# A change to a kernel

A Trainium2 kernel in raw Bass. Each change is traced through the code before it is run; then its result is given, and at the end why.

## The inputs

From the reference program:

~~~python
D_MODEL = 2048
BATCH = 1
SEQ = 256
DEPTH = 1
HG_HEADS = 8
HG_KDIM = 128
HG_VDIM = 128
HG_QF = HG_HEADS * HG_KDIM
HG_WIDTH = HG_HEADS * HG_VDIM
HG_CHUNK = 64
AT_HEADS = 16
AT_KV_HEADS = 2
AT_HEAD_DIM = 64
AT_GROUP = AT_HEADS // AT_KV_HEADS
AT_WIDTH = AT_HEADS * AT_HEAD_DIM
AT_KV_WIDTH = AT_KV_HEADS * AT_HEAD_DIM
WINDOW = 128
BLOCK = 128
D_FF = 4 * D_MODEL
EPS = 1e-6
SPLIT_SIZES = (HG_QF, HG_QF, HG_WIDTH, HG_WIDTH, AT_WIDTH, AT_KV_WIDTH, AT_KV_WIDTH, D_MODEL, D_MODEL)
D_IN = sum(SPLIT_SIZES)
N_DIFF_HEADS = 8
DIFF_QK_DIM = 64
DIFF_V_DIM = 2 * DIFF_QK_DIM
N_DSA_HEADS = 8
DSA_HEAD_DIM = 128
N_IDX_HEADS = 16
IDX_DIM = 64
INDEX_TOPK = 256
D_FF_2 = ((8 * D_MODEL // 3 + 255) // 256) * 256
ROPE_THETA = 500000.0
ROPE_FRACTION = 4
Q_BLOCK = 128
ADA_CHUNKS = 6
RMS_EPS = 1e-6
DIFF_Q = N_DIFF_HEADS * 2 * DIFF_QK_DIM
DIFF_K = N_DIFF_HEADS * 2 * DIFF_QK_DIM
DIFF_V = N_DIFF_HEADS * DIFF_V_DIM
DSA_Q = N_DSA_HEADS * DSA_HEAD_DIM
IDX_K = IDX_DIM
def setup_inputs(seed=0):
    out = dict(first_inputs(seed))
    for name, value in second_inputs(seed + 1).items():
        if name != "x":
            out[name + "_2"] = value
    return out
def setup_inputs(seed=0):
    import zlib
    import numpy as np
    out = dict(_drawn_inputs(seed))
    spreads = {}
    factors = {'q_norm': 3.48,
     'k_norm': 3.366,
     'sinks': 6.792,
     'g_attn_pre_2': 3.259,
     'g_attn_post_2': 4.676,
     'g_ffn_pre_2': 3.479,
     'g_ffn_post_2': 4.841,
     'lambda_q1_2': 64.0,
     'lambda_k1_2': 200.0,
     'lambda_q2_2': 4.103,
     'g_diff_sub_2': 5.543}
    for name, (base, spread) in spreads.items():
        noise = np.random.default_rng([zlib.crc32(name.encode()), seed]).standard_normal(out[name].shape)
        drawn = base * np.exp(spread * noise) if base else spread * noise
        out[name] = __import__('jax').numpy.asarray(drawn.astype(out[name].dtype))
    for name, factor in factors.items():
        out[name] = (out[name] * factor).astype(out[name].dtype)
    return out
~~~

## The kernel

This version passes the check below. Parts that the changes do not touch are left out, as marked.

~~~python
from contextlib import ExitStack
import numpy as np
import concourse.bass as bass
from concourse import mybir
F32 = mybir.dt.float32
F32R = mybir.dt.float32r
I32 = mybir.dt.int32
ACT = mybir.ActivationFunctionType
ALU = mybir.AluOpType
AX = mybir.AxisListType
P = 128
T = 256
# ... lines 13 to 18 left out
SC = 3 * P
QT = (slice(0, P), slice(P, SC))
KEYS = (P, T)
Z_HQ, Z_HF, Z_HI, Z_HG, Z_AQ, Z_AK, Z_AV, Z_AK_RAW, Z_MIX = 0, 8, 16, 24, 32, 40, 42, 43, 32
Z_DQ, Z_DK, Z_DV, Z_SQ, Z_SK, Z_SV, Z_IQ, Z_IKW, Z_IK, Z_FF2 = 0, 8, 16, 24, 32, 33, 34, 42, 43, 32
# ... lines 24 to 29 left out
    def __init__(self, before, steps, wide=None):
# ... lines 31 to 68 left out
ADA_FOLDED, ADA_OUT, ADA_BACK, ADA_CLOSED = ({at_half + later: m for m, at_half in enumerate(ADA_FOLDS_AT)}
# ... lines 70 to 74 left out
def build(nc, x, norm_mix, w_in, lb_logits, hg_norm, q_norm, k_norm, sinks, w_hg_out, w_at_out,
# ... lines 76 to 84 left out
    with ctx:
# ... lines 86 to 176 left out
        tok = at("tok", [P, 2, 2, P], F32, 172)
# ... lines 178 to 184 left out
        pt1 = at("pt1", [P, 4, 3 * P], F32, 112)
        vt1 = at("vt1", [P, 2, P], F32, 118)
# ... lines 187 to 196 left out
        ps = ctx.enter_context(nc.psum_tensor("ps", [P, 8, 512], F32))
        sems = {}
        def sem(name):
            if name not in sems:
                sems[name] = ctx.enter_context(nc.semaphore(name))
            return sems[name]
# ... lines 203 to 217 left out
        def _(sp):
            slots = raw[:].rearrange("p s (k n) -> p s k n", k=KT_PANEL)
            def load(p, slot, parts):
                sp.wait_ge(wl_ready, 2 * p + 2)
                for n, (c0, width, src) in enumerate(parts):
# ... lines 223 to 229 left out
            def small(dst, src, signal=small_loaded):
                loads[signal] += 1
                sp.dma_start(dst, src).then_inc(signal, 16)
            def small_arrays():
# ... lines 234 to 242 left out
                for i, v in enumerate((lambda_q1_2, lambda_k1_2, lambda_q2_2, lambda_k2_2)):
# ... lines 244 to 266 left out
            for q in range(4):
                for i, w in enumerate((whg, wat)):
# ... lines 269 to 295 left out
            for i, (lay, k0) in enumerate(((L8A, 2), (L8B, 0))):
# ... lines 297 to 317 left out
            for s in range(4):
                for k in range(3):
                    load(tail + 24 + 3 * s + k, (3 * s + k) % 4,
                         [(0, 512, wd2[:, 32 + 4 * k:36 + 4 * k, 512 * s:512 * s + 512])])
            for q in range(4):
                sp.wait_ge(sem("row_updated"), 8 + q + 1)
                sp.dma_start(out[0, 0:P, 512 * q:512 * q + 512], x_back[:, 0, 512 * q:512 * q + 512]
                             ).then_inc(sem("out_stored"), 16)
            sp.wait_ge(sem("out_stored"), 128)
        def feat(i):
            return cols[:, i:i + 1]
        R_OUT, R_A, R_MIXED, R_F, R_FF = range(5)
        FILL_MIX, FILL_MIXED, FILL_FFN, FILL_A, FILL_ATT, FILL_F = range(6)
        pair_norms = ([(Z_AQ + 2 * j, 0, 2 * j, qgain) for j in range(4)]
                      + [(Z_AK, 0, 8, feat(C_KN))] + [(Z_HI + 2 * j, 1, 2 * j, feat(C_HG)) for j in range(4)]
                      + [(Z_DV + 2 * j, 1, 2 * j, gdiff) for j in range(4)])
        PN_Q, PN_HG, PN_DIFF = range(0, 4), range(4, 9), range(9, 13)
        PN_SETS = [PN_Q, PN_HG, PN_DIFF]
        ropes = ([(Z_IQ + 2 * j, 2, 0) for j in range(4)] + [(Z_SK, 1, 1), (Z_IK, 1, 0)]
                 + [(Z_SQ + 2 * j, 2, 1) for j in range(4)] + [(2 * j, 2, 0) for j in range(8)])
        ROPE_AT = dict(zip((20, 22, 28, 29, 30, 31, 36, 38, 44, 46, 51, 53, 58, 59, 66, 68, 74, 75), range(18)))
        ROLL_AT = dict(zip((18, 20, 26, 27, 28, 29, 34, 36, 42, 44, 49, 51, 56, 57, 64, 66, 72, 73), range(18)))
        def roll_rows(w):
            n, heads = (8, (0, 64)) if w == 0 else (16, (0,))
            return [(h + a, h + n - a, n) for h in heads for a in (0, n)]
        def half(m):
            return slice(64 * (m % 2), 64 * (m % 2) + 64)
        def vsems(name):
            return {s: sem(f"{name}_{s}") for s in (
                "scored", "masked", "peaked", "maxed", "expd", "weighted", "turned", "pt_ready", "mixed", "out_hi")}
# ... lines 348 to 353 stand in the diff
        DSA_UNITS = {60 + 3 * u: u for u in range(4)}
        DIFF_UNITS = {76 + 2 * u: u for u in range(8)}
        SECOND_HALVES = 88
        def narrow_tile(i, n):
            return (Z_SQ, Z_SQ + 4, Z_DQ, Z_DQ + 4, Z_DK, Z_DK + 4)[i] + n
        def bank(t, n):
            return 4 * (t % 2) + n
        @block.tensor
        def _(pe):
            def step(p, dp, t, dt, tiles, rhs, panels=4, split=None, after={}):
                pe.wait_ge(tile_summed, 4 * (t + dt) + 4)
                last = len(tiles) - 1
                for h in range(2 * panels):
                    slot = (2 * p + h) % WH_SLOTS
                    if split is not None:
                        pe.wait_ge(split[0], split[1] + 2 * h + 2)
                    pe.wait_ge(wl_ready, 2 * (p + dp) + h + 9)
                    for n, (c0, m) in enumerate(tiles):
                        b = bank(t, n)
                        for kk in range(2):
                            k = 2 * h + kk
                            w0 = 512 * kk + c0
                            nc.tensor.matmul(ps[0:m, b, :], wh[:, slot, w0:w0 + m], rhs(n, k), start=k == 0, stop=False)
                        for kk in range(2):
                            k = 2 * h + kk
                            w0 = 512 * kk + c0
                            mm = nc.tensor.matmul(ps[0:m, b, 0:T], wl[:, slot, w0:w0 + m], rhs(n, k)[:, 0:T],
                                                  start=False, stop=k == 4 * panels - 1)
                        if h == 2 * panels - 1 and n < last:
                            mm.then_inc(tile_done, 1 if n < last - 1 else 4 - last)
# ... lines 384 to 457 left out
            def pair_sums(ns, b, part=None):
                for n in part or ns:
# ... lines 460 to 466 left out
            def pair_spreads(ns, banks, part=None):
                pe.wait_ge(sem("set_inverted"), PN_SETS.index(ns) + 1)
                for i, n in enumerate(ns):
                    if part is not None and n not in part:
# ... lines 471 to 497 left out
            for j in range(4):
                first_turn(j)
            step(0, 0, 0, 0, FULL, from_hs, split=(sem("hs_lo"), 0),
                 after=dict([(h, first_turn_after(4 + h)) for h in range(4)] + [(5, vectors_turn)]))
            pe.wait_ge(sem("hs_lo"), ND)
            pe.wait_ge(sem("cols_ready"), 3)
            step(4, 0, 1, 0, FULL, from_hs)
            def normed_part(k, c0):
                return hs[:, k, c0:c0 + P]
            for s in range(2, 4):
                step(4 * s, 0, s, 0, FULL, from_hs)
            for d in range(2):
                pe.wait_ge(tile_summed, 20 + 4 * d)
                across(d, 16 + 4 * d, 4, 4 * d, normed_part)
            for s in range(6, 10):
                if s < 8:
                    pe.wait_ge(sem("v_ready"), 2 * s - 10)
                step(4 * s, 0, s - 2, 0, FULL, from_hs)
            def query_sums():
                pe.wait_ge(tile_summed, 4 * 9 + 4)
                pair_sums(PN_Q, 4)
            step(40, 0, 8, 0, FULL[:2], from_hs, after={3: query_sums})
            def hg_turn(h):
                e = h % 4
                pe.wait_ge(sem("hg_prepared"), 4 * h + 4)
                if h == 0:
                    pe.wait_ge(sem("pair_normed"), 4)
                else:
                    pe.wait_ge(sem("hg_tok"), h)
                    pe.wait_ge(sem("hg_att"), h)
# ... lines 528 to 548 stand in the diff
            def hg_out(h):
                pe.wait_ge(sem("hg_att"), h + 1)
                pe.wait_ge(sem("hg_state"), 3 * (h + 1))
                if h:
                    pe.wait_ge(sem("hg_out"), h)
                o = ps[:, 7, 0:T]
                for i in range(2):
                    nc.tensor.matmul(o[:, i * P:(i + 1) * P], z[:, Z_HI + h, i * P:(i + 1) * P], att[:, h % 2, i * P:(i + 1) * P],
                                     start=True, stop=False)
                    for c in range(max(1, 2 * i), 2 * i + 2):
                        mm = nc.tensor.matmul(o[:, 64 * c:64 * c + 64], st[:, h % 2, c - 1, :],
                                              ec[:, h % 4, 64 * c:64 * c + 64], start=False, stop=c == 2 * i + 1)
                mm.then_inc(sem("hg_mixed"), 1)
            def keys_double():
                pe.wait_ge(sem("masks_loaded"), 48)
                pe.wait_ge(sem("hg_tok"), 8)
                for h in range(2):
                    mm = nc.tensor.matmul(ps[:, 4, h * T:(h + 1) * T], dup[:, h, :], z[:, Z_AK_RAW, :],
                                          start=True, stop=True)
                mm.then_inc(sem("keys_doubled"), 1)
            def values_turn():
                pe.wait_ge(sem("hg_out"), 8)
                for kt in range(2):
                    mm = nc.tensor.transpose(ps[:, 7, kt * P:(kt + 1) * P], z[:, Z_AV, kt * P:(kt + 1) * P], ident[:])
                mm.then_inc(sem("v_turned"), 1)
            def swa_scores(u):
                g, heads = unit_heads(u)
                pe.wait_ge(sem("pair_normed"), 9)
                if u:
                    pe.wait_ge(SWA["masked"], 2 * u)
                for j, m in enumerate(heads):
                    for qt in range(2):
                        mm = nc.tensor.matmul(ps[:, 4 + j, QT[qt]],
                                              z[half(m), Z_AQ + 2 * g + m // 2, qt * P:(qt + 1) * P],
                                              z[half(m), Z_AK + g // 2, 0:KEYS[qt]], start=True, stop=True)
                    mm.then_inc(SWA["scored"], 1)
            def swa_turn(u):
                pe.wait_ge(SWA["weighted"], 4 * (u + 1))
                if u:
                    pe.wait_ge(sem("swa_out_lo"), u)
                for j in range(2):
                    for i in range(3):
                        mm = nc.tensor.transpose(ps[:, 6 + j, i * P:(i + 1) * P],
                                                 smw1[:, u % 4, j, i * P:(i + 1) * P], ident[:])
                    mm.then_inc(SWA["turned"], 1)
            def swa_mix(u):
# ... lines 595 to 608 stand in the diff
                    pair_spreads(PN_Q, (4, 5, 6, 7))
                h, later = (n - 2) // 2, n % 2
                if later and 1 <= h <= 8:
                    hg_out(h - 1)
                if 0 <= h < 8:
                    if later:
                        hg_states(h)
                    else:
                        hg_turn(h)
                if n == 20:
                    keys_double()
                if n in (21, 22, 23):
                    pair_sums(PN_HG, 5, part=PN_HG[2 * n - 42:2 * n - 40])
                if n == 24:
                    values_turn()
                if n == 25:
                    pe.wait_ge(sem("v_ready"), 5)
                    pair_spreads(PN_HG, (4, 5, 6, 7), part=PN_HG[:4])
                if n == 26:
                    pair_spreads(PN_HG, (4, 5, 6, 7), part=PN_HG[4:])
                if n % 2 == 0 and (n - 28) // 2 in UNITS:
                    swa_scores((n - 28) // 2)
                if n % 2 == 0 and (n - 34) // 2 in UNITS:
                    swa_turn((n - 34) // 2)
                if n % 2 == 1 and (n - 35) // 2 in UNITS:
                    swa_mix((n - 35) // 2)
            def heads_of_first_after(n):
                return lambda: heads_of_first(n)
            for s in range(8):
                if s < 2:
# ... lines 639 to 674 left out
                across(18 + d, L4.panel + 4 * d, 4, (4, 6, 0, 2)[d], mixed_part,
                       split=(sem("hs_lo"), ND * FILL_MIXED) if d == 0 else None,
                       after={2: out_turn_after(d - 1) if d else mixed_turn_after(3)})
            def ffn_chunk(c):
                t = LF1.step + 4 * c
                for s in range(4):
                    if s < 2:
                        pe.wait_ge(across_summed, 8 * c + 4 + 4 * s)
                    if (c, s) == (0, 0):
                        pe.wait_ge(sem("hs_lo"), ND * FILL_FFN + 8)
                    if (c, s) == (0, 1):
                        pe.wait_ge(sem("rooted"), 1)
                    step(LF1.panel + 4 * s, 32 * c, t + s, 0, FULL, from_hs,
                         split=(sem("hs_lo"), ND * FILL_FFN) if (c, s) == (0, 0) else None,
                         after={1: out_turn_after(3), 4: factors_across} if (c, s) == (0, 0) else {})
                pe.wait_ge(tile_summed, 4 * (t + 4) + 4)
                for d in range(4):
                    if d == 2:
                        pe.wait_ge(tile_summed, 4 * (t + 4) + 8)
                    across(22 + 4 * c + d, LF1.panel + 32 * c + 16 + 4 * d, 4, (4, 6, 0, 2)[d], ff_part,
                           split=(sem("ff_lo"), 16 * c) if d == 0 else None, apart=4 if (c, d) == (3, 3) else 0)
            for c in range(4):
                ffn_chunk(c)
            rows_turns(0)
            def index_prepare():
                pe.wait_ge(tile_summed, 4 * L8B.step + 8)
                nc.tensor.matmul(ps[:, 7, 0:T], dup[0:64, 0, :], z[0:64, Z_IKW, :], start=True, stop=True
                                 ).then_inc(sem("keys_doubled"), 1)
                for kt in range(2):
                    nc.tensor.transpose(ps[:, 6, kt * P:(kt + 1) * P], z[:, Z_SV, kt * P:(kt + 1) * P], ident[:])
# ... lines 705 to 722 stand in the diff
                    pe.wait_ge(sem("rope_done"), 10)
                else:
                    pe.wait_ge(DSA["masked"], 2 * u)
                for j in range(2):
                    for qt in range(2):
                        mm = nc.tensor.matmul(ps[:, 4 + j, QT[qt]], z[:, Z_SQ + 2 * u + j, qt * P:(qt + 1) * P],
                                              z[:, Z_SK, 0:KEYS[qt]], start=True, stop=True)
                    mm.then_inc(DSA["scored"], 1)
            def dsa_turn(u):
                pe.wait_ge(DSA["weighted"], 4 * (u + 1))
                if u:
                    pe.wait_ge(DSA["out_hi"], u)
                for j in range(2):
                    for i in range(3):
                        mm = nc.tensor.transpose(ps[:, 6 + j, i * P:(i + 1) * P],
                                                 smw1[:, u % 4, j, i * P:(i + 1) * P], ident[:])
                    mm.then_inc(DSA["turned"], 1)
            def mix(dst, v, w):
                nc.tensor.matmul(dst[:, 0:P], v[:, 0, :], w[:, 0:P], start=True, stop=True)
                nc.tensor.matmul(dst[:, P:T], v[:, 0, :], w[:, P:2 * P], start=True, stop=False)
                return nc.tensor.matmul(dst[:, P:T], v[:, 1, :], w[:, 2 * P:3 * P], start=False, stop=True)
            def dsa_mix(u):
                pe.wait_ge(DSA["pt_ready"], 2 * (u + 1))
                for j in range(2):
                    mix(ps[:, 6, j * T:(j + 1) * T], vts, pt1[:, 2 * (u % 2) + j, :]).then_inc(DSA["mixed"], 1)
            def diff_scores(u):
                pe.wait_ge(sem("rope_done"), 16 if u < 4 else 18)
                if u:
                    pe.wait_ge(DIFF["masked"], 2 * u)
                for j in range(2):
                    for qt in range(2):
                        mm = nc.tensor.matmul(ps[:, 4 + j, QT[qt]], z[half(j), Z_DQ + u, qt * P:(qt + 1) * P],
                                              z[half(j), Z_DK + u, 0:KEYS[qt]], start=True, stop=True)
                    mm.then_inc(DIFF["scored"], 1)
            def diff_turn(u):
                pe.wait_ge(DIFF["weighted"], 4 * (u + 1))
                if u:
                    pe.wait_ge(DIFF["pt_ready"], u)
                else:
                    pe.wait_ge(DSA["out_hi"], 4)
                for i in range(3):
                    mm = nc.tensor.transpose(ps[:, 6, i * P:(i + 1) * P], smw1[:, u % 4, 0, i * P:(i + 1) * P],
                                             ident[:])
                mm.then_inc(DIFF["turned"], 1)
            def diff_mix(u):
                pe.wait_ge(DIFF["pt_ready"], u + 1)
                pe.wait_ge(sem("v_ready"), 9 if u < 4 else 11)
                if u:
                    pe.wait_ge(DIFF["out_hi"], u)
                mix(ps[:, 7, 0:T], vtd[:, :, u, :], pt1[:, u % 2, :]).then_inc(DIFF["mixed"], 1)
# ... lines 773 to 780 stand in the diff
                    dsa_turn(DSA_UNITS[n - 6])
                if n - 7 in DSA_UNITS:
                    dsa_mix(DSA_UNITS[n - 7])
                if n in DIFF_UNITS:
                    diff_scores(DIFF_UNITS[n])
                if n - 6 in DIFF_UNITS:
                    diff_turn(DIFF_UNITS[n - 6])
                if n - 7 in DIFF_UNITS:
                    diff_mix(DIFF_UNITS[n - 7])
                if n == 94:
                    pe.wait_ge(DIFF["masked"], 16)
                    pair_sums(PN_DIFF, 4, part=PN_DIFF[0:2])
                if n == 97:
                    pair_sums(PN_DIFF, 4, part=PN_DIFF[2:3])
                if n == 98:
                    pair_sums(PN_DIFF, 4, part=PN_DIFF[3:4])
                if n == 100:
                    pe.wait_ge(sem("spread_loaded"), 3)
                    pair_spreads(PN_DIFF, (5, 6, 7, 4))
            pe.wait_ge(across_summed, 36)
            step(L7.panel, 0, L7.step, 0, FULL, from_hs, split=(sem("hs_lo"), ND * FILL_A),
                 after={h: turn_after(0, 3 + h) for h in range(5)})
            step(L7.panel + 4, 0, L7.step + 1, 0, FULL, from_hs)
            step(L7.panel + 8, 0, L7.step + 2, 0, FULL[:2] + [(2 * P, 80)], from_hs)
            def narrow_step(i):
                p = L7N.panel + 4 * i
                if i == 0:
                    pe.wait_ge(tile_summed, 4 * L8B.step + 4)
                for h in range(8):
                    slot = (2 * p + h) % WH_SLOTS
                    pe.wait_ge(wl_ready, 2 * p + h + 9)
                    for n, (c0, m) in enumerate(FULL):
# ... lines 813 to 857 left out
            for c in range(3):
# ... lines 859 to 861 left out
                for s in range(steps):
# ... lines 863 to 869 left out
                    first = (c, s) == (0, 0)
                    step(up + 4 * s, 0, t + s, 0, FULL, from_hs, split=(sem("hs_lo"), ND * FILL_F) if first else None,
                         after={h: turn_after(1, 3 + h) for h in range(5)} if first else {})
# ... lines 873 to 879 left out
        def _(act):
# ... lines 881 to 912 left out
            def copy_halves(t, dt, p_end, dp, widths=(P, P, P, P)):
                last = len(widths) - 1
                for n, m in enumerate(widths):
# ... lines 916 to 957 left out
            def rows_out(a, p_end, b, dst, d):
                for r in range(2):
# ... lines 960 to 963 left out
                    nc.scalar.activation(dst[:, r, 512 * d:512 * d + 512], ps[:, b + r, :], ACT.Copy
# ... lines 965 to 1060 left out
            for s in range(6, 11):
                for h in range(8):
# ... lines 1063 to 1076 left out
                    if (s, h) == (8, 1):
                        act.wait_ge(sem("trig_made"), 6)
                        for part, cols_ in spread_in:
                            act.dma_start(part[:], k_spread[:, cols_]).then_inc(sem("spread_in"), 16)
# ... lines 1081 to 1083 left out
                    if (s, h) == (9, 4):
                        act.wait_ge(sem("spread_in"), 32)
                        for part, cols_ in spread_in:
                            nc.scalar.activation(spread[:, cols_], part[:], ACT.Copy
# ... lines 1088 to 1097 left out
            def hg_token(h):
# ... lines 1099 to 1101 left out
                nc.scalar.activation(tok[:, h % 2, :, :], ps[:, 4, 0:T].rearrange("p (a c) -> p a c", a=2),
# ... lines 1103 to 1105 left out
            def swa_exps(u):
                act.wait_ge(SWA["maxed"], u + 1)
                for j in range(2):
                    for qt in range(2):
                        p = smw1[:, u % 4, j, QT[qt]]
                        i = 2 * j + qt
                        nc.scalar.activation(p, p, ACT.Exp, bias=nmx4[:, u % 4, i:i + 1],
                                             accum_out=su4[:, u % 4, i:i + 1]).then_inc(SWA["expd"], 1)
                nc.scalar.activation(es4[:, u % 4, :], es4[:, u % 4, :], ACT.Exp).then_inc(SWA["expd"], 1)
            def swa_pt(u):
                if u >= 2:
                    act.wait_ge(SWA["mixed"], 2 * (u - 1))
                for j in range(2):
                    act.wait_ge(SWA["turned"], 2 * u + j + 1)
                    nc.scalar.activation(pt1[:, 2 * (u % 2) + j, :], ps[:, 6 + j, 0:3 * P], ACT.Copy
                                         ).then_inc(SWA["pt_ready"], 1)
            def swa_high(u):
                act.wait_ge(sem("ohg_lo"), 8)
                act.wait_ge(SWA["mixed"], 2 * (u + 1))
                nc.scalar.activation(oat[:, u, 0:T], ps[:, 6, 0:T], ACT.Copy).then_inc(SWA["out_hi"], 1)
            def heads_of_first(n):
# ... lines 1127 to 1139 left out
                if n == 24:
                    act.wait_ge(sem("v_turned"), 1)
                    nc.scalar.activation(vt1[:], ps[:, 7, 0:2 * P].rearrange("p (a c) -> p a c", a=2), ACT.Copy
# ... lines 1143 to 1235 left out
                            row_square(8 * R_A + 7, R_A, x_rows, 3, 1, across_summed, 40)
                            row_roots(R_A, 3, OTHERS)
                            hs_high(0, 0)
                            hs_high(0, 1)
                            hs_high(0, 2)
                        feed(2 * p + h + 4, 32 * c)
                        if c == 3 and d and h == 1:
                            row_squares(R_A, x_rows, d - 1, across_summed, 30 + 2 * d)
                            x_spill(d - 1)
            for c in range(4):
                hidden(c)
                down(c)
            x_spill(3)
            act.dma_start(mask[:], k_causal).then_inc(sem("masks_loaded"), 16)
            def rope_roll(r):
                t0, n, w = ropes[r]
                act.wait_ge(sem("rolled_clear"), 1)
                if r < 4:
                    act.wait_ge(tile_summed, 4 * (L7.step + r // 2) + 12)
                elif r == 4:
                    act.wait_ge(tile_summed, 4 * L8B.step + 8)
                elif r == 5:
                    act.wait_ge(sem("keys_ready"), 2)
                else:
                    act.wait_ge(sem("proj_copied"), 2 * (r - 5))
                if r >= 4:
                    act.wait_ge(sem("rope_sin"), r - 3)
                rows = roll_rows(w)
                for i, (to, frm, count) in enumerate(rows):
# ... lines 1265 to 1271 stand in the diff
            def exps(v, u):
                act.wait_ge(v["maxed"], u + 1)
                for j in range(2):
                    for qt in range(2):
                        p = smw1[:, u % 4, j, QT[qt]]
                        i = 2 * j + qt
                        nc.scalar.activation(p, p, ACT.Exp, bias=nmx4[:, u % 4, i:i + 1],
                                             accum_out=su4[:, u % 4, i:i + 1]).then_inc(v["expd"], 1)
            def dsa_pt(u):
                if u >= 2:
                    act.wait_ge(DSA["mixed"], 2 * (u - 1))
                for j in range(2):
                    act.wait_ge(DSA["turned"], 2 * u + j + 1)
                    nc.scalar.activation(pt1[:, 2 * (u % 2) + j, :], ps[:, 6 + j, 0:3 * P], ACT.Copy
                                         ).then_inc(DSA["pt_ready"], 1)
            def dsa_high(u):
                act.wait_ge(DSA["mixed"], 2 * (u + 1))
                nc.scalar.activation(z[:, Z_SQ + 2 * u:Z_SQ + 2 * u + 2, :],
                                     ps[:, 6, :].rearrange("p (a t) -> p a t", a=2), ACT.Copy
                                     ).then_inc(DSA["out_hi"], 1)
            def diff_pt(u):
                act.wait_ge(DSA["mixed"], 8)
                if u >= 2:
                    act.wait_ge(DIFF["mixed"], u - 1)
                act.wait_ge(DIFF["turned"], u + 1)
                nc.scalar.activation(pt1[:, u % 2, :], ps[:, 6, 0:3 * P], ACT.Copy).then_inc(DIFF["pt_ready"], 1)
            def diff_high(u):
                act.wait_ge(DIFF["mixed"], u + 1)
                nc.scalar.activation(z[:, Z_DV + u, :], ps[:, 7, 0:T], ACT.Copy).then_inc(DIFF["out_hi"], 1)
            def attention_high(tiles):
                for j in tiles:
                    src = z[:, (Z_SQ if j < 8 else Z_DV - 8) + j, :]
                    nc.scalar.activation(hs[:, j, 0:T], src, ACT.Copy).then_inc(sem("hs_hi"), 1)
            def heads_of_second(n):
                if n == 25:
                    keys_out(Z_IK, 1, 2, 7)
                    act.wait_ge(sem("v_turned"), 2)
                    nc.scalar.activation(vts[:], ps[:, 6, 0:2 * P].rearrange("p (a c) -> p a c", a=2), ACT.Copy
                                         ).then_inc(sem("v_ready"), 1)
                    nc.scalar.activation(iw, ps[:, 6, 2 * P:2 * P + 32].rearrange("p (a c) -> p a c", a=2), ACT.Copy,
                                         scale=1.0 / 32).then_inc(sem("v_ready"), 1)
                if n < 5:
# ... lines 1314 to 1321 stand in the diff
                                  ).then_inc(sem("row_spilled"), 16)
                if n == 88:
                    act.wait_ge(sem("row_spilled"), 16)
                    act.wait_ge(sem("hs_lo"), ND * FILL_ATT + 8)
                    act.dma_start(ga_row[:], row_spill[0:1, :].to_broadcast([P, D])).then_inc(sem("row_loaded"), 16)
                if n - 1 in DSA_UNITS:
                    exps(DSA, DSA_UNITS[n - 1])
                if n - 6 in DSA_UNITS:
                    dsa_pt(DSA_UNITS[n - 6])
                if n - 7 in DSA_UNITS:
                    dsa_high(DSA_UNITS[n - 7])
                if 81 <= n < 85:
                    act.wait_ge(DSA["out_hi"], 4)
                    act.wait_ge(half_used, 2 * (L7V.panel + 4) + n - 81 + 5)
                    attention_high((2 * n - 162, 2 * n - 161))
                if n == 86:
                    act.wait_ge(sem("rope_sin"), 18)
                    act.dma_start(spread_in2[:], k_spread).then_inc(sem("spread_in"), 16)
                if n == 90:
                    act.wait_ge(sem("spread_in"), 48)
                    nc.scalar.activation(spread[:], spread_in2[:], ACT.Copy).then_inc(sem("spread_loaded"), 1)
                if n - 7 in DIFF_UNITS:
                    diff_high(DIFF_UNITS[n - 7])
                if n - 1 in DIFF_UNITS:
                    exps(DIFF, DIFF_UNITS[n - 1])
                if n - 6 in DIFF_UNITS:
                    diff_pt(DIFF_UNITS[n - 6])
                if n in (88, 92, 96, 97):
                    j = (88, 92, 96, 97).index(n)
                    act.wait_ge(DIFF["out_hi"], 2 * j + 2)
# ... lines 1352 to 1478 left out
        def _(dve):
# ... lines 1480 to 1522 left out
            def total(t, dt, n, dst, m=P, inc=1):
                dve.wait_ge(half_copied, 4 * (t + dt) + n + 1)
                nc.vector.tensor_tensor(dst, ps[0:m, bank(t, n), 0:T], te[0:m, n, :], ALU.add
# ... lines 1526 to 1551 left out
            def row_add(a, p_end, b, dst, src, d, r):
# ... lines 1553 to 1557 left out
                nc.vector.tensor_tensor(dst[:, r, c], src[:, r, c], ps[:, b + r, :], ALU.add).then_inc(across_summed, 1)
            def rows_add(a, p_end, b, dst, src, d):
                for r in range(2):
                    row_add(a, p_end, b, dst, src, d, r)
# ... lines 1562 to 1573 left out
            FILLS = [(R_A, x_rows, a_rows, a1, mod[:, 0:ND], FILL_A), (R_F, x_back, f_rows, a2, mod[:, 48:48 + ND], FILL_F)]
            def rows_normed(f, q, r):
                i, src, dst, _, _, _ = FILLS[f]
                c = slice(512 * q, 512 * q + 512)
                nc.vector.tensor_scalar(dst[:, r, c], src[:, r, c], row_root[i][:, r:r + 1], None, ALU.mult
# ... lines 1579 to 1614 left out
            def pair_scale(ns, banks, part=None):
                for i, n in enumerate(ns):
                    if part is not None and n not in part:
# ... lines 1618 to 1721 left out
            def hg_shift(lo, n):
                b = slice(lo % 4, lo % 4 + n)
                cb = chunked(cum[:, lo:lo + n, :])
                for dst, at_ in ((ea, 31), (ed, 63)):
                    nc.vector.tensor_tensor(chunked(dst[:, b, :]), cb,
# ... lines 1727 to 1733 left out
            def hg_products(h):
                for dst, src in ((ed, Z_HF), (eb, Z_HF), (ea, Z_HQ), (ec, Z_HQ)):
                    if dst is ec:
                        dve.wait_ge(sem("hg_decay"), max(1, h - 2))
                    nc.vector.tensor_tensor(dst[:, h % 4, :], dst[:, h % 4, :], z[:, src + h, :], ALU.mult
# ... lines 1739 to 1752 left out
                        dve.wait_ge(sem("hg_func"), 3)
                        k8 = z[:, Z_HF:Z_HF + 8, :]
                        nc.vector.tensor_scalar(k8, k8, -1.0, 1.0, ALU.mult, ALU.add).then_inc(sem("hg_key"), 1)
                        dve.wait_ge(sem("masks_loaded"), 48)
                    if s == 7 and h in (3, 4, 5, 6):
                        for j in (2 * h - 6, 2 * h - 5):
                            nc.vector.tensor_tensor_scan(cum[:, j, :], scan1[:], cum[:, j, :], 0.0, ALU.mult, ALU.add
                                                         ).then_inc(sem("hg_cum"), 1)
                    if (s, h) == (7, 7):
                        dve.wait_ge(sem("hg_cum"), 8)
                        hg_shift(0, 4)
                    if (s, h) == (8, 2):
                        nc.vector.memset(att[:], 0.0).then_inc(sem("att_cleared"), 1)
                        hg_decay(0, 4, 4)
                        dve.wait_ge(sem("hg_key"), 1)
                    if s == 8 and h in (3, 4, 5, 6):
                        hg_products(h - 3)
                    if (s, h) == (9, 0):
                        link(nc.vector.memset(factors[:].bitcast(F32), 0.0))
                    if (s, h) == (10, 4):
                        pair_invert(PN_Q)
                if s < 10:
                    for n in range(4):
                        total(s - 2, 0, n, z[:, 4 * s + n, :])
            def hg_mask(h):
                dve.wait_ge(sem("hg_scored"), h + 1)
                if h >= 2:
                    dve.wait_ge(sem("hg_mixed"), h - 1)
                nc.vector.copy_predicated(att[:, h % 2, :], hmask[:], ps[:, 5, 0:T]).then_inc(sem("hg_att"), 1)
# ... lines 1782 to 1788 stand in the diff
                        dve.wait_ge(sem("hg_state"), 3 * h + c)
                        ins = nc.vector.scalar_tensor_tensor(
                            out=st[:, h % 2, c, :], in0=st[:, h % 2, c - 1, :],
                            scalar=dl[:, h % 4, c:c + 1], in1=kv, op0=ALU.mult, op1=ALU.add)
                    ins.then_inc(sem("hg_state"), 1)
            def hg_store(h):
                dve.wait_ge(sem("hg_mixed"), h + 1)
                nc.vector.tensor_copy(z[:, Z_HI + h, :], ps[:, 7, 0:T]).then_inc(sem("hg_out"), 1)
            def swa_mask(u):
                g, heads = unit_heads(u)
                b = u % 4
                if u >= 4:
                    dve.wait_ge(SWA["turned"], 2 * (u - 3))
                for j, m in enumerate(heads):
                    dve.wait_ge(SWA["scored"], 2 * u + j + 1)
                    slope = float(np.float32(2.0) ** np.float32(-8.0 * (4 * g + m + 1) / 16))
                    nc.vector.scalar_tensor_tensor(out=smw1[:, b, j, :], in0=mask[:], scalar=-slope,
                                                   in1=ps[:, 4 + j, 0:SC], op0=ALU.mult, op1=ALU.add
                                                   ).then_inc(SWA["masked"], 1)
                dve.wait_ge(SWA["masked"], 2 * u + 2)
                m3, e3 = (a[:, b, :].rearrange("p (m a) -> p m a", a=2) for a in (mx4, es4))
                for qt in range(2):
                    nc.vector.tensor_reduce(m3[:, :, qt], smw1[:, b, :, QT[qt]], AX.X, ALU.max
                                            ).then_inc(SWA["peaked"], 1)
                dve.wait_ge(SWA["peaked"], 2 * u + 2)
                sk = sink_b[:, 2 * u:2 * u + 2].unsqueeze(2).to_broadcast([P, 2, 2])
                link(nc.vector.tensor_tensor(m3, m3, sk, ALU.max))
                link(nc.vector.tensor_tensor(e3, sk, m3, ALU.subtract))
                nc.vector.tensor_scalar(nmx4[:, b, :], mx4[:, b, :], -1.0, None, ALU.mult).then_inc(SWA["maxed"], 1)
            def swa_weigh(u):
                b = u % 4
                dve.wait_ge(SWA["expd"], 5 * (u + 1))
                link(nc.vector.tensor_tensor(su4[:, b, :], su4[:, b, :], es4[:, b, :], ALU.add))
                link(nc.vector.reciprocal(rs4[:, b, :], su4[:, b, :]))
                for j in range(2):
                    for qt in range(2):
                        p = smw1[:, b, j, QT[qt]]
                        i = 2 * j + qt
                        nc.vector.tensor_scalar(p, p, rs4[:, b, i:i + 1], None, ALU.mult
                                                ).then_inc(SWA["weighted"], 1)
            def swa_low(u):
                dve.wait_ge(SWA["out_hi"], u + 1)
# ... lines 1831 to 1837 left out
            def heads_of_first(n):
# ... lines 1839 to 1857 left out
                if n == 25:
                    pair_scale(PN_HG, (4, 5, 6, 7), part=PN_HG[:4])
                if n == 26:
                    pair_scale(PN_HG, (4, 5, 6, 7), part=PN_HG[4:])
# ... lines 1862 to 1959 left out
            def modulate(dst, m0, c0, one):
                link(nc.vector.scalar_tensor_tensor(out=dst, in0=mod[:, m0:m0 + ND], scalar=one,
# ... lines 1962 to 1993 left out
            def index_add(i):
                dve.wait_ge(sem("idx_relu"), i + 1)
                for qt in range(2):
                    if i:
                        dve.wait_ge(sem("idx_added"), 2 * i + qt - 1)
                    nc.vector.scalar_tensor_tensor(out=sc[:, QT[qt]], in0=rl[:, i % 4, QT[qt]],
                                                   scalar=iw[:, qt, i:i + 1], in1=sc[:, QT[qt]],
                                                   op0=ALU.mult, op1=ALU.add).then_inc(sem("idx_added"), 1)
            picked = sem("picked")
            def pick(r):
# ... lines 2004 to 2006 left out
                for find in (True, False):
                    for qt in range(2):
                        if n >= 2:
                            dve.wait_ge(picked, n - 1)
                        if find:
                            ins = nc.vector.max(m8[:, qt, :], sc[:, QT[qt]])
                        else:
                            ins = nc.vector.match_replace(sc[:, QT[qt]], m8[:, qt, :], sc[:, QT[qt]], TAKEN)
# ... lines 2015 to 2021 left out
            def mask_and_max(v, u, scale, add):
# ... lines 2023 to 2029 left out
                for qt in range(2):
                    nc.vector.tensor_reduce(m3[:, :, qt], smw1[:, b, :, QT[qt]], AX.X, ALU.max
# ... lines 2032 to 2034 left out
            def dsa_weigh(u):
# ... lines 2036 to 2038 left out
                for j in range(2):
                    for qt in range(2):
                        p = smw1[:, b, j, QT[qt]]
# ... lines 2042 to 2049 left out
            def diff_weigh(u):
# ... lines 2051 to 2054 left out
                for qt in range(2):
                    p2 = smw1[:, b, 1, QT[qt]]
                    nc.vector.tensor_scalar(p2, p2, rs4[:, b, 2 + qt:3 + qt], None, ALU.mult
                                            ).then_inc(DIFF["weighted"], 1)
                for qt in range(2):
                    p1, p2 = smw1[:, b, 0, QT[qt]], smw1[:, b, 1, QT[qt]]
# ... lines 2061 to 2106 left out
            for s in range(3):
# ... lines 2108 to 2112 left out
                if s < 2:
                    for n in range(4):
                        total(L7.step + s, 0, n, z[:, Z_IQ + 4 * s + n, :])
                else:
                    for n, (t0, m) in enumerate(((Z_SK, P), (Z_SV, P), (Z_IKW, 80))):
# ... lines 2118 to 2228 left out
def constants():
# ... lines 2230 to 2233 left out
    for w, width in enumerate((64, 128)):
# ... lines 2235 to 2244 left out
    dist = np.concatenate([(qt * P + p)[:, None] - np.arange(KEYS[qt])[None, :] for qt in range(2)], axis=1)
# ... lines 2246 to 2276 left out
~~~

## The check

Each version is built for the chip and then run in the instruction-level simulator with its race detector on. The run must end, and the outputs must be finite and agree with the reference within bounds. A version can fail by a data race, a semaphore race, a deadlock, NaN or inf, wrong values, a read of memory that it has not written, or a refusal by the build. The simulator fills memory that was never written with NaN and refuses most reads of bytes that still belong to an earlier tile.

## Change 1, to the kernel above

~~~diff
--- before.py
+++ after.py
@@ -348,6 +348,8 @@
         SWA = vsems("swa")
         UNITS = range(8)
         GATE_HALVES = 64
+        def kv_sums(c):
+            return ps[:, (6, 5, 6)[c], (0, T, P)[c]:(P, T + P, T)[c]]
         def unit_heads(u):
             return u // 2, (2 * (u % 2), 2 * (u % 2) + 1)
         DIFF, DSA = vsems("diff"), vsems("dsa")
@@ -528,21 +530,22 @@
                 for i in range(2):
                     mm = nc.tensor.transpose(ps[:, 4, i * P:(i + 1) * P], ed[:, e, i * P:(i + 1) * P], ident[:])
                 mm.then_inc(sem("hg_turned"), 1)
+                if h:
+                    pe.wait_ge(sem("hg_state"), 3 * h - 1)
                 for i in range(2):
                     mm = nc.tensor.matmul(ps[:, 5, i * P:(i + 1) * P], eb[:, e, i * P:(i + 1) * P],
                                           ea[:, e, i * P:(i + 1) * P], start=True, stop=True)
                 mm.then_inc(sem("hg_scored"), 1)
             def hg_states(h):
                 pe.wait_ge(sem("hg_tok"), h + 1)
+                pe.wait_ge(sem("hg_att"), h + 1)
                 if h:
                     pe.wait_ge(sem("hg_state"), 3 * h)
                 else:
                     pe.wait_ge(sem("v_ready"), 4)
-                for c in (0, 2, 1):
+                for c in range(3):
                     r = half(c)
-                    if c == 1:
-                        pe.wait_ge(sem("hg_kv"), 2 * h + 1)
-                    mm = nc.tensor.matmul(ps[:, 6, c * P:(c + 1) * P], tok[r, h % 2, c // 2, :],
+                    mm = nc.tensor.matmul(kv_sums(c), tok[r, h % 2, c // 2, :],
                                           z[r, Z_HI + h, c // 2 * P:c // 2 * P + P], start=True, stop=True)
                     if c:
                         mm.then_inc(sem("hg_kv"), 1)
@@ -595,14 +598,14 @@
                 g, heads = unit_heads(u)
                 pe.wait_ge(sem("v_ready"), 5)
                 pe.wait_ge(SWA["pt_ready"], 2 * (u + 1))
-                for j, m in enumerate(heads):
-                    dst = ps[half(m), 6, 0:T]
-                    v = vt1[:, :, 64 * (g // 2):64 * (g // 2) + 64]
-                    w = pt1[:, 2 * (u % 2) + j, :]
-                    nc.tensor.matmul(dst[:, 0:P], v[:, 0, :], w[:, 0:P], start=True, stop=True)
-                    nc.tensor.matmul(dst[:, P:T], v[:, 0, :], w[:, P:2 * P], start=True, stop=False)
-                    mm = nc.tensor.matmul(dst[:, P:T], v[:, 1, :], w[:, 2 * P:3 * P], start=False, stop=True)
-                    mm.then_inc(SWA["mixed"], 1)
+                v = vt1[:, :, 64 * (g // 2):64 * (g // 2) + 64]
+                for part in range(3):
+                    for j, m in enumerate(heads):
+                        dst = ps[half(m), 6, (0, P, P)[part]:(P, T, T)[part]]
+                        w = pt1[:, 2 * (u % 2) + j, part * P:(part + 1) * P]
+                        mm = nc.tensor.matmul(dst, v[:, part // 2, :], w, start=part < 2, stop=part != 1)
+                        if part == 2:
+                            mm.then_inc(SWA["mixed"], 1)
             def heads_of_first(n):
                 if n == 0:
                     pe.wait_ge(sem("spread_loaded"), 2)
@@ -705,18 +708,21 @@
                     mm = nc.tensor.transpose(ps[:, 6, 2 * P + 16 * kt:2 * P + 16 * kt + 16],
                                              z[64:80, Z_IKW, kt * P:(kt + 1) * P], ident[64:80, 64:80])
                 mm.then_inc(sem("v_turned"), 1)
-            def index_scores(i):
-                if i == 0:
+            def index_scores(f):
+                if f == 0:
                     pe.wait_ge(sem("rope_done"), 6)
                     pe.wait_ge(sem("v_ready"), 7)
                     pe.wait_ge(sem("keys_ready"), 2)
-                if i >= 4:
-                    pe.wait_ge(sem("idx_relu"), i - 3)
-                for qt in range(2):
-                    mm = nc.tensor.matmul(ps[:, 4 + i % 4, QT[qt]],
-                                          z[half(i), Z_IQ + i // 2, qt * P:(qt + 1) * P],
-                                          z[half(i), Z_IK, 0:KEYS[qt]], start=True, stop=True)
-                mm.then_inc(sem("idx_scored"), 1)
+                else:
+                    pe.wait_ge(sem("idx_relu"), 4 * f)
+                for j in range(2):
+                    for qt in range(2):
+                        for i in (4 * f + 2 * j, 4 * f + 2 * j + 1):
+                            mm = nc.tensor.matmul(ps[:, 4 + i % 4, QT[qt]],
+                                                  z[half(i), Z_IQ + i // 2, qt * P:(qt + 1) * P],
+                                                  z[half(i), Z_IK, 0:KEYS[qt]], start=True, stop=True)
+                            if qt:
+                                mm.then_inc(sem("idx_scored"), 1)
             def dsa_scores(u):
                 if u == 0:
                     pe.wait_ge(sem("idx_relu"), 16)
@@ -773,8 +779,8 @@
             def heads_of_second(n):
                 if n == 25:
                     index_prepare()
-                if 33 <= n < 49:
-                    index_scores(n - 33)
+                if n in (33, 37, 41, 45):
+                    index_scores((n - 33) // 4)
                 if n in DSA_UNITS:
                     dsa_scores(DSA_UNITS[n])
                 if n - 6 in DSA_UNITS:
@@ -1265,7 +1271,7 @@
                     act.dma_start(rolled[to:to + count, r % 4, 0:n, :], z[frm:frm + count, t0:t0 + n, :]
                                   ).then_inc(sem(f"rope_rolled{r % 4}"), 16 if i < len(rows) - 1 else 64 - 16 * i)
             def index_relu(i):
-                act.wait_ge(sem("idx_scored"), i + 1)
+                act.wait_ge(sem("idx_scored"), i // 2 * 2 + 2)
                 if i >= 4:
                     act.wait_ge(sem("idx_added"), 2 * (i - 3))
                 nc.scalar.activation(rl[:, i % 4, :], ps[:, 4 + i % 4, 0:SC], ACT.Relu).then_inc(sem("idx_relu"), 1)
@@ -1314,8 +1320,10 @@
                     hs_high(0, 3 + n)
                 if n in ROLL_AT:
                     rope_roll(ROLL_AT[n])
-                if 33 <= n < 49:
-                    index_relu(n - 33)
+                if 33 <= n < 49 and (n - 33) % 4 < 2:
+                    first = (n - 33) // 4 * 4 + (n - 33) % 4 * 2
+                    index_relu(first)
+                    index_relu(first + 1)
                 if n == 60:
                     act.wait_ge(sem("gain_ready"), 1)
                     act.dma_start(row_spill[0].rearrange("(j p) -> p j", p=P), ga, allow_slow_non_contiguous=True
@@ -1782,7 +1790,7 @@
             def hg_advance(h):
                 dve.wait_ge(sem("hg_kv"), 2 * h + 2)
                 for c in range(3):
-                    kv = ps[:, 6, c * P:(c + 1) * P]
+                    kv = kv_sums(c)
                     if c == 0:
                         ins = nc.vector.tensor_copy(st[:, h % 2, 0, :], kv)
                     else:
~~~

### Trace

1. Hunks in diff order.
- `kv_sums(c)`: c=0 gives bank 6 columns 0:128, c=1 gives bank 5 columns 256:384, c=2 gives bank 6 columns 128:256.
- `hg_turn`: new wait `hg_state >= 3h-1` before the bank 5 scores, for h > 0.
- `hg_states`: new wait `hg_att >= h+1`, order 0,1,2, inner wait on `hg_kv` removed, destination `kv_sums(c)`.
- `swa_mix`: six matmuls reordered, parts outside and heads inside, bank 6.
- `index_scores`: four heads per call, banks 4 to 7, semaphores `idx_relu` and `idx_scored`; called at n = 33, 37, 41, 45.
- `index_relu`: the wait becomes `i // 2 * 2 + 2`, with two calls at each of two n out of four.
- `hg_advance`: reads `kv_sums(c)`.

2. `kv_sums` shapes: each is [128, 128] fp32, 512 bytes per partition, inside one 2 KiB bank. The largest column is 384 of 512. Writer and reader use the same function, so chunk c is read where it was written.

3. Row tiles in `hg_states`. `half(0)` and `half(2)` are partitions 0:64 and `half(1)` is 64:128, so c=1 runs on another row tile. The Trainium skill's PSUM page says two TensorE writes from different row tiles into one bank and quadrant collide. The old code put all three in bank 6 and separated c=1 by a wait on `hg_kv`. Does removing that wait expose a collision? c=0 and c=2 share row tile 0 and bank 6, while c=1 is alone in bank 5. No two overlapping writes from different row tiles share a bank.

4. What else touches bank 5 near c=1? `hg_turn(h)` writes columns 0:256 with all 128 rows, and DVE reads them in `hg_mask(h)`, which increments `hg_att`. `hg_states(h)` now waits `hg_att >= h+1`. For h=0 that is 1, for h=4 it is 5, for h=7 it is 8: the mask read, and through `hg_scored` the score write, are complete before c=1. That wait closes the DVE bank conflict.

5. The other direction: DVE reads bank 5 in `hg_advance(h)` at c=1 while PE goes on to `hg_turn(h+1)`. Each advance raises `hg_state` by three, in c order on one engine. `hg_turn(1)` waits for 2, which are c=0 and c=1 of head 0; `hg_turn(4)` waits for 11 = 9+2; `hg_turn(7)` for 20 = 18+2. The bank 5 read is finished, and with it the c=1 matmul, since the advance waited `hg_kv >= 2h+2`. The c=2 read still outstanding is in bank 6, which `hg_turn` does not write.

6. Bank 6 for the next head: `hg_states(h+1)` waits `hg_state >= 3(h+1)`, so its last reader is done. For h=0 the `v_ready >= 4` wait is kept. After head 7, `pair_sums(PN_HG, 5, ...)` enters bank 5 at n=21. At n=19 `h` is 8 and `hg_out(7)` runs, waiting `hg_state >= 24`; PE reaches n=21 only after that wait, so the last c=1 read is closed.

7. Counts of `hg_kv`: c=1 and c=2 increment, two per head as before (previously c=2 and c=1). The skill's TensorE page states that matmuls complete in program order, so `2h+2` covers c=0 as well. The accumulation bits are not at stake: each matmul here is a group of its own with `start=True`, and the scores group in bank 5 has been consumed.

8. Can the new `hg_turn` wait make a cycle? `hg_turn(h)` needs `hg_advance(h-1)`, which needs `hg_states(h-1)`, issued one n earlier on PE, which needs `hg_mask(h-1)`, fed by `hg_turn(h-1)`. That chain runs backwards only. A cycle would need DVE to issue `hg_mask(h)` before `hg_advance(h-1)`. The DVE dispatch lines 1839 to 1857 are left out, so the printed lines show no such cycle but do not exclude it.

9. `swa_mix` by hand, u=0: heads 0 and 1, outputs at partitions 0:64 and 64:128 of bank 6. Part 0 writes columns 0:128, `start` true, `stop` true. Part 1 writes 128:256, true and false. Part 2 writes 128:256, false and true. `v` index `part // 2` gives 0, 0, 1, and `w` takes blocks 0, 1, 2: the same six products as before. Does head 1's `start` at part 1 clear head 0's open group? By the PSUM page a clear covers the bank times the quadrants written; head 1 writes quadrants 2 and 3, head 0 has 0 and 1. The partial sum survives. All operands have K=128, so only column tiles differ, and those may share a bank on disjoint partitions.

10. `mixed` still rises by two per u. `swa_high` waits `2(u+1)`, both heads; `swa_pt` waits `2(u-1)`, whole units. The overwritten transposes in bank 6 were copied by `pt_ready >= 2(u+1)`. For u=7 that is 16, unchanged.

11. `index_scores(0)`: j=0 covers i=0 (rows 0:64, bank 4) and i=1 (rows 64:128, bank 5), alternating over qt; j=1 covers i=2 in bank 6 and i=3 in bank 7. Each bank sees one row tile only, since i%4 fixes the parity. f=1 waits `idx_relu >= 4`, f=3 waits 12: all four banks have been read. `rope_done`, `v_ready` and `keys_ready` guard f=0, so banks 6 and 7 of `index_prepare` are free. i reaches 15, and `Z_IQ + 7` is the last tile.

12. `idx_scored` rises once per i at qt=1. `index_relu(0)` and `(1)` wait 2, `(6)` and `(7)` wait 8, `(14)` and `(15)` wait 16. ACT therefore enters banks 4 and 5 after both heads complete, while PE writes 6 and 7.

13. Relu schedule: n=33 gives 0,1; n=34 gives 2,3; n=37 gives 4,5; n=38 gives 6,7; n=46 gives 14,15: sixteen in all. PE at n=37 needs relu 3, issued at 34. Relu 7 at n=38 waits `idx_added >= 8`, adds 0 to 3, whose inputs are relus from n=34 or earlier. Relu 15 waits 24, adds 0 to 11, whose last relu was issued at n=42. No add needed depends on a later relu. DVE's exact n for each add is left out.

14. `rl` slot i%4 is rewritten only after add i-4, as `2(i-3)` still enforces. `dsa_scores(0)` waits `idx_relu >= 16`, so bank 4 is free there.

15. The riskiest new access is the c=1 sum in bank 5, closed by `hg_att >= h+1` before its write and `hg_state >= 3h-1` after its read. The remaining exposure is the unprinted DVE ordering, which could only give a hang. The forecast is that the version passes.

Verdict before the run: it passes the check (chance of passing: 88 in 100).

### Result

The version passed the check. It also gave the right result on a Trainium2 chip.

## Why change 1 passed

A near version failed with a data race:

~~~text
PsumBankConflict: PSUM bank conflict (core 0): PE WRITE(ps) and the earlier DVE READ(ps) both use PSUM bank 5, partitions 0-31, and nothing orders them: the earlier instruction is DVE instruction #236 and engine PE is only synchronized with DVE instructions through #233.
Prior Instruction I-20493 : DVE CopyPredicated wait:S[hg_scored]>=1 out=[dt.float32@att_108_set:[[512, 128], [1, 256]]] in=[dt.int32@hmask_104_set:[[256, 128], [1, 256]], dt.float32@ps_set+2560:[[4096, 128], [1, 256]]]  update:S[hg_att]++1
[cut]
~~~

From that version to this one:

~~~diff
--- before.py
+++ after.py
@@ -531,4 +531,6 @@
                     mm = nc.tensor.transpose(ps[:, 4, i * P:(i + 1) * P], ed[:, e, i * P:(i + 1) * P], ident[:])
                 mm.then_inc(sem("hg_turned"), 1)
+                if h:
+                    pe.wait_ge(sem("hg_state"), 3 * h - 1)
                 for i in range(2):
                     mm = nc.tensor.matmul(ps[:, 5, i * P:(i + 1) * P], eb[:, e, i * P:(i + 1) * P],
@@ -537,4 +539,5 @@
             def hg_states(h):
                 pe.wait_ge(sem("hg_tok"), h + 1)
+                pe.wait_ge(sem("hg_att"), h + 1)
                 if h:
                     pe.wait_ge(sem("hg_state"), 3 * h)
~~~

The change moves the c=1 sum into bank 5, `(6, 5, 6)[c]`, columns 256:384. `hg_mask` reads columns 0:256 of that bank. Disjoint columns do not help: the Trainium skill's PSUM page says two engines on one bank and quadrant collide whatever the columns.

Two added lines order the accesses. Before the sum, `pe.wait_ge(sem("hg_att"), h + 1)` holds PE until `copy_predicated` for head h has completed. After it, `pe.wait_ge(sem("hg_state"), 3 * h - 1)` holds the next scores until the advance has read c=1: for h=1 it waits for 2, the updates of c=0 and c=1 of head 0.

The near version lacks both. Its message names a DVE CopyPredicated with `S[hg_scored]>=1`, so head 0, reading bank 5. The PE instruction is cut. It is likely the c=1 matmul of `hg_states(0)`, which had only `hg_tok`, raised by ACT, and `v_ready`; `hg_turn(1)` already waited `hg_att` 1. The `hg_att` line closes this pair. A near version missing only the `hg_state` line is not run.

Before the change all three sums lay in bank 6, away from the mask's read. The new form also keeps row tiles apart: c=0 and c=2 use partitions 0:64 into bank 6, c=1 uses 64:128 into bank 5.

The trace in hindsight. The forecast was right. Step 4 decided it, with step 5 for the reverse direction; the near version's message bears out step 4's DVE conflict. One step is incomplete. Step 8 says a cycle would need DVE to issue `hg_mask(h)` before `hg_advance(h-1)`, but the new `hg_att` wait adds a second way: `hg_advance(h)` issued before `hg_mask(h)` would wait on `hg_kv` from `hg_states(h)`, which waits for that mask. The other steps hold. Recounted: waits of 2, 11 and 20 for heads 1, 4 and 7; `hg_out(7)` at n=19 waits 24, before `pair_sums` at n=21; `index_relu` 6 and 7 wait 8, 14 and 15 wait 16; `idx_added` 8 and 24 for relus 7 and 15. Step 8 rested on the left-out DVE dispatch lines and step 13 on the unseen n of each add. The simulator pass and the chip run both ended, which settles the hang doubt of both steps.

To carry over. When a matmul output moves to another PSUM bank, list every other engine's access to that bank, disjoint columns included, and find a wait on its completion both before the new write and after the new read.
